# Rescheduling the modulation row sections (g1 and g2) among the gate and output projections, with a new staging buffer for g2, moved waits, and a new order in the weight-piece ring

A Trainium2 kernel in raw Bass, reviewed for correctness before it was run.

## The reference

~~~python
import jax, jax.numpy as jnp
from jax import lax
import numpy as np
D_MODEL = 1024
BATCH = 1
SEQ = 128
DEPTH = 1
DEC_BATCH = 1
DEC_SEQ = 256
PAST_LEN = 128
GRID_W = 64
FOURIER_WIDTH = D_MODEL
N_FOURIER_GROUPS = 8
FOURIER_GROUP_DIM = FOURIER_WIDTH // N_FOURIER_GROUPS
N_RET_HEADS = D_MODEL // 256
RET_HEAD_DIM = 128
RET_WIDTH = N_RET_HEADS * RET_HEAD_DIM
CHUNK = 128
IN_WIDTH = FOURIER_WIDTH + 4 * RET_WIDTH + 2 * D_MODEL
N_EXPERTS = 64
N_EXPERT_GROUPS = 8
TOPK_GROUPS = 4
TOP_K = 8
EXPERT_DIM = 256
SHARED_DIM = 256
ROUTED_SCALE = 2.5
ROPE_BASE = 10000.0
EPS = 1e-6
kernel_name = 'hybrid_fnet_retention_moe_diffusion_step'
def _rmsnorm(x, g):
    xf = x.astype(jnp.float32)
    y = xf * lax.rsqrt(jnp.mean(xf * xf, axis=-1, keepdims=True) + EPS)
    return (y * g.astype(jnp.float32)).astype(x.dtype)
def _grid_rope(length):
    rows = length // GRID_W
    r = jnp.repeat(jnp.arange(rows, dtype=jnp.float32), GRID_W)
    col = jnp.tile(jnp.arange(GRID_W, dtype=jnp.float32), rows)
    nf = RET_HEAD_DIM // 4
    inv = ROPE_BASE ** (-jnp.arange(nf, dtype=jnp.float32) / nf)
    ar = r[:, None] * inv[None]
    ac = col[:, None] * inv[None]
    ang = jnp.concatenate([ar, ar, ac, ac], axis=-1)[:, None, :]
    return jnp.cos(ang), jnp.sin(ang)
def _apply_rope(x, cos, sin):
    nf = RET_HEAD_DIM // 4
    xs = x.reshape(*x.shape[:-1], 2, 2, nf)
    rot = jnp.stack([-xs[..., 1, :], xs[..., 0, :]], axis=-2).reshape(x.shape)
    return x * cos + rot * sin
def _retention_scan(q, k, v, log_gamma, s0, include_diag):
    b, length, h, dk = q.shape
    dv = v.shape[-1]
    n = length // CHUNK
    qc = q.reshape(b, n, CHUNK, h, dk)
    kc = k.reshape(b, n, CHUNK, h, dk)
    vc = v.reshape(b, n, CHUNK, h, dv)
    pos = jnp.arange(CHUNK, dtype=jnp.float32)
    diff = pos[:, None] - pos[None, :]
    allowed = (diff >= 0) if include_diag else (diff > 0)
    decay = jnp.where(allowed[None], jnp.exp(log_gamma[:, None, None] * jnp.where(allowed, diff, 0.0)[None]), 0.0)
    scores = jnp.einsum('bnihd,bnjhd->bnhij', qc, kc) * decay[None, None]
    intra = jnp.einsum('bnhij,bnjhe->bnihe', scores, vc)
    k_w = jnp.exp(log_gamma[:, None] * (CHUNK - 1.0 - pos)[None])
    kv = jnp.einsum('bnjhd,hj,bnjhe->nbhde', kc, k_w, vc)
    g_chunk = jnp.exp(log_gamma * CHUNK)[None, :, None, None]
    def step(s, kv_n):
        return g_chunk * s + kv_n, s
    s_final, s_prev = lax.scan(step, s0, kv)
    q_w = jnp.exp(log_gamma[:, None] * (pos + 1.0)[None])
    cross = jnp.einsum('bnihd,hi,nbhde->bnihe', qc, q_w, s_prev)
    return (intra + cross).reshape(b, length, h, dv), s_final
def _parallel_mixer(h, s0_f, s0_b, rope, w_in, decay_f, decay_b, gn_g, w_four, w_ret, w_o):
    b, length, _ = h.shape
    proj = h @ w_in
    cuts = [FOURIER_WIDTH, FOURIER_WIDTH + RET_WIDTH, FOURIER_WIDTH + 2 * RET_WIDTH,
            FOURIER_WIDTH + 3 * RET_WIDTH, FOURIER_WIDTH + 4 * RET_WIDTH,
            FOURIER_WIDTH + 4 * RET_WIDTH + D_MODEL]
    u_f, q, k, v, g, gate_f, gate_r = jnp.split(proj, cuts, axis=-1)
    uf = u_f.reshape(b, length, N_FOURIER_GROUPS, FOURIER_GROUP_DIM).astype(jnp.float32)
    f_mix = jnp.fft.fftn(uf, axes=(1, 3), norm='ortho').real
    f_out = f_mix.reshape(b, length, FOURIER_WIDTH).astype(h.dtype) @ w_four
    q = q.reshape(b, length, N_RET_HEADS, RET_HEAD_DIM).astype(jnp.float32)
    k = k.reshape(b, length, N_RET_HEADS, RET_HEAD_DIM).astype(jnp.float32)
    v = v.reshape(b, length, N_RET_HEADS, RET_HEAD_DIM).astype(jnp.float32)
    if rope is not None:
        cos, sin = rope
        q = _apply_rope(q, cos, sin)
        k = _apply_rope(k, cos, sin)
    q = q * (RET_HEAD_DIM ** -0.5)
    lg_f = jax.nn.log_sigmoid(decay_f.astype(jnp.float32))
    lg_b = jax.nn.log_sigmoid(decay_b.astype(jnp.float32))
    o_f, s_f = _retention_scan(q, k, v, lg_f, s0_f.astype(jnp.float32), True)
    o_b, s_b = _retention_scan(q[:, ::-1], k[:, ::-1], v[:, ::-1], lg_b, s0_b.astype(jnp.float32), False)
    o = o_f + o_b[:, ::-1]
    mu = jnp.mean(o, axis=-1, keepdims=True)
    var = jnp.mean(jnp.square(o - mu), axis=-1, keepdims=True)
    o = ((o - mu) * lax.rsqrt(var + EPS)).reshape(b, length, RET_WIDTH) * gn_g.astype(jnp.float32)
    r_out = (o.astype(h.dtype) * jax.nn.silu(g)) @ w_ret
    merged = jax.nn.sigmoid(gate_f) * f_out + jax.nn.sigmoid(gate_r) * r_out
    return merged @ w_o, s_f, s_b
def _moe(h, w_router, router_bias, we_g, we_u, we_d, ws_g, ws_u, ws_d):
    b, length, d = h.shape
    t = h.reshape(b * length, d)
    scores = jax.nn.sigmoid((t @ w_router).astype(jnp.float32))
    biased = scores + router_bias.astype(jnp.float32)
    per_group = N_EXPERTS // N_EXPERT_GROUPS
    grouped = biased.reshape(-1, N_EXPERT_GROUPS, per_group)
    group_score = jnp.sum(lax.top_k(grouped, 2)[0], axis=-1)
    _, g_idx = lax.top_k(group_score, TOPK_GROUPS)
    g_mask = jnp.sum(jax.nn.one_hot(g_idx, N_EXPERT_GROUPS, dtype=jnp.float32), axis=1) > 0
    e_mask = jnp.repeat(g_mask, per_group, axis=-1)
    _, idx = lax.top_k(jnp.where(e_mask, biased, -jnp.inf), TOP_K)
    w = jnp.take_along_axis(scores, idx, axis=-1)
    w = w / jnp.sum(w, axis=-1, keepdims=True) * ROUTED_SCALE
    combine = jnp.einsum('tk,tke->te', w, jax.nn.one_hot(idx, N_EXPERTS, dtype=jnp.float32)).astype(h.dtype)
    hid = jax.nn.silu(jnp.einsum('td,edf->tef', t, we_g)) * jnp.einsum('td,edf->tef', t, we_u)
    routed = jnp.einsum('tef,efd->td', hid * combine[..., None], we_d)
    shared = (jax.nn.silu(t @ ws_g) * (t @ ws_u)) @ ws_d
    return (routed + shared).reshape(b, length, d)
def _trunk_layer(x, cond, s0_f, s0_b, rope, w_ada, b_ada, norm1_g, norm2_g, w_in, decay_f, decay_b, gn_g,
                 w_four, w_ret, w_o, w_router, router_bias, we_g, we_u, we_d, ws_g, ws_u, ws_d):
    mod = jax.nn.silu(cond) @ w_ada + b_ada
    sh1, sc1, g1, sh2, sc2, g2 = jnp.split(mod[:, None, :], 6, axis=-1)
    h = _rmsnorm(x, norm1_g) * (1.0 + sc1) + sh1
    mix, s_f, s_b = _parallel_mixer(h, s0_f, s0_b, rope, w_in, decay_f, decay_b, gn_g, w_four, w_ret, w_o)
    x = x + g1 * mix
    h = _rmsnorm(x, norm2_g) * (1.0 + sc2) + sh2
    x = x + g2 * _moe(h, w_router, router_bias, we_g, we_u, we_d, ws_g, ws_u, ws_d)
    return x, s_f, s_b
def setup_inputs(seed: int = 0) -> dict:
    key = jax.random.key(seed)
    ks = jax.random.split(key, 32)
    f32 = jnp.float32
    n = lambda i, shape, s: jax.random.normal(ks[i], shape, f32) * s
    gam = 1.0 - 2.0 ** (-5.0 - jnp.arange(N_RET_HEADS, dtype=f32))
    decay0 = jnp.log(gam) - jnp.log1p(-gam)
    st_shape = (DEC_BATCH, DEPTH, N_RET_HEADS, RET_HEAD_DIM, RET_HEAD_DIM)
    return {
        'x_prompt': n(0, (BATCH, SEQ, D_MODEL), 1.0),
        'x_sample': n(1, (DEC_BATCH, DEC_SEQ, D_MODEL), 1.0),
        'state_ret_fwd': n(2, st_shape, 0.5),
        'state_ret_bwd': n(3, st_shape, 0.5),
        'c': n(4, (DEC_BATCH, D_MODEL), 1.0),
        'c_ctx': n(5, (D_MODEL,), 1.0),
        'w_ada': n(6, (DEPTH, D_MODEL, 6 * D_MODEL), 0.5 * D_MODEL ** -0.5),
        'b_ada': n(7, (DEPTH, 6 * D_MODEL), 0.02),
        'norm1_g': 1.0 + n(8, (DEPTH, D_MODEL), 0.01),
        'norm2_g': 1.0 + n(9, (DEPTH, D_MODEL), 0.01),
        'w_in': n(10, (DEPTH, D_MODEL, IN_WIDTH), D_MODEL ** -0.5),
        'ret_decay_fwd': decay0[None] + n(11, (DEPTH, N_RET_HEADS), 0.01),
        'ret_decay_bwd': decay0[None] + n(12, (DEPTH, N_RET_HEADS), 0.01),
        'ret_gn_g': 1.0 + n(13, (DEPTH, RET_WIDTH), 0.01),
        'w_four_out': n(14, (DEPTH, FOURIER_WIDTH, D_MODEL), FOURIER_WIDTH ** -0.5),
        'w_ret_out': n(15, (DEPTH, RET_WIDTH, D_MODEL), RET_WIDTH ** -0.5),
        'w_out': n(16, (DEPTH, D_MODEL, D_MODEL), D_MODEL ** -0.5),
        'w_router': n(17, (DEPTH, D_MODEL, N_EXPERTS), D_MODEL ** -0.5),
        'router_bias': n(18, (DEPTH, N_EXPERTS), 0.01),
        'w_exp_gate': n(19, (DEPTH, N_EXPERTS, D_MODEL, EXPERT_DIM), D_MODEL ** -0.5),
        'w_exp_up': n(20, (DEPTH, N_EXPERTS, D_MODEL, EXPERT_DIM), D_MODEL ** -0.5),
        'w_exp_down': n(21, (DEPTH, N_EXPERTS, EXPERT_DIM, D_MODEL), EXPERT_DIM ** -0.5),
        'w_shared_gate': n(22, (DEPTH, D_MODEL, SHARED_DIM), D_MODEL ** -0.5),
        'w_shared_up': n(23, (DEPTH, D_MODEL, SHARED_DIM), D_MODEL ** -0.5),
        'w_shared_down': n(24, (DEPTH, SHARED_DIM, D_MODEL), SHARED_DIM ** -0.5),
        'final_norm_g': 1.0 + n(25, (D_MODEL,), 0.01),
    }
def reference(x_prompt, x_sample, state_ret_fwd, state_ret_bwd, c, c_ctx, w_ada, b_ada, norm1_g, norm2_g,
              w_in, ret_decay_fwd, ret_decay_bwd, ret_gn_g, w_four_out, w_ret_out, w_out, w_router, router_bias,
              w_exp_gate, w_exp_up, w_exp_down, w_shared_gate, w_shared_up, w_shared_down, final_norm_g):
    rope = _grid_rope(x_sample.shape[1])
    zeros = jnp.zeros((x_prompt.shape[0], N_RET_HEADS, RET_HEAD_DIM, RET_HEAD_DIM), jnp.float32)
    xc = x_prompt
    xs = x_sample
    new_f = []
    new_b = []
    for layer in range(DEPTH):
        lw = (w_ada[layer], b_ada[layer], norm1_g[layer], norm2_g[layer], w_in[layer], ret_decay_fwd[layer],
              ret_decay_bwd[layer], ret_gn_g[layer], w_four_out[layer], w_ret_out[layer], w_out[layer],
              w_router[layer], router_bias[layer], w_exp_gate[layer], w_exp_up[layer], w_exp_down[layer],
              w_shared_gate[layer], w_shared_up[layer], w_shared_down[layer])
        xc, s_f, s_b = _trunk_layer(xc, c_ctx[None, :], zeros, zeros, None, *lw)
        new_f.append(s_f)
        new_b.append(s_b)
        xs, _, _ = _trunk_layer(xs, c, state_ret_fwd[:, layer], state_ret_bwd[:, layer], rope, *lw)
    y_prompt = _rmsnorm(xc, final_norm_g)
    y_sample = _rmsnorm(xs, final_norm_g)
    new_state_fwd = jnp.stack(new_f, axis=1)
    new_state_bwd = jnp.stack(new_b, axis=1)
    return (y_prompt, y_sample, new_state_fwd, new_state_bwd)
_drawn_inputs = setup_inputs
def setup_inputs(seed=0):
    import zlib
    import numpy as np
    out = dict(_drawn_inputs(seed))
    spreads = {}
    factors = {'state_ret_fwd': 5.785,
     'state_ret_bwd': 4.86,
     'norm1_g': 5.297,
     'norm2_g': 3.075,
     'ret_gn_g': 6.639,
     'final_norm_g': 5.604}
    for name, (base, spread) in spreads.items():
        noise = np.random.default_rng([zlib.crc32(name.encode()), seed]).standard_normal(out[name].shape)
        drawn = base * np.exp(spread * noise) if base else spread * noise
        out[name] = __import__('jax').numpy.asarray(drawn.astype(out[name].dtype))
    for name, factor in factors.items():
        out[name] = (out[name] * factor).astype(out[name].dtype)
    return out
~~~

## The kernel before

This version passed the check below.

Parts that the change does not touch are left out, as marked.

~~~python
import numpy as np
import concourse.bass as bass
from concourse import mybir
from concourse.alu_op_type import AluOpType as ALU
from contextlib import ExitStack
F32 = mybir.dt.float32
BF16 = mybir.dt.bfloat16
I32 = mybir.dt.int32
ACT = mybir.ActivationFunctionType
AX = mybir.AxisListType
P = 128
D = 1024
KC = D // P
CTX, LAT = 128, 256
T = CTX + LAT
TT = T // P
HC, HL = CTX // 2 + 1, LAT // 2 + 1
HALF = HL + HC
H = 4
RW = H * P
G = 8
E = 64
EG = 8
TOPG = 4
ED = 256
SLOTS = 64
PAIRS = E // 2
FSLOTS = 32
DUOS = 3
LAST = PAIRS + DUOS
FURTHER = 40
EPS = 1e-6
ROUTED_SCALE = 2.5
GRID_W = 64
ROPE_BASE = 10000.0
BIG = 3.0e38
CELL = 2048
PIECE = 2 * CELL
NPIECE_SLOTS = 6
NSLOT = 4
EXPERT = 3 * CELL
NOVER = (T - SLOTS) // FSLOTS
KEEP = 4
ROW = D + E
BANKS = 8
def constants():
# ... lines 47 to 49 left out
    parts["ident_pair"] = np.tile(np.eye(E), (P // E, 1))
# ... lines 51 to 68 left out
    parts["before"] = (a(P)[:, None] < a(P)[None]).astype(float)
    parts["item"] = np.tile(a(P)[None], (P, 1))
    parts["token"] = np.tile(a(T)[None] - T, (P, 1))
    parts["tie"] = np.tile((a(EG)[None] < a(EG)[:, None]).astype(float).reshape(1, -1), (P, 1))
    parts["over"] = np.tile((SLOTS + FSLOTS * a(NOVER))[None], (P, 1))
    p = a(P)
    cols = [p + 1, p + 1 + P, LAT - p, LAT - P - p, CTX - 1 - p, p,
            p % SLOTS + 1, p % FSLOTS + 1, p, p % 32 == 0, p % 32 == 1, 0 * p + 1,
            *[np.where(p // FSLOTS % 2 == h, p % FSLOTS + 1, 1e6) for h in range(2)]]
    parts["cols"] = np.stack([np.asarray(c, float) for c in cols], 1)
    at, out, n = {}, [], 0
    for k in ["ident", "cols"] + [k for k in parts if k not in ("ident", "cols")]:
        v = parts[k]
        at[k] = (n, n + v.shape[1])
        n += v.shape[1]
        out.append(v.astype(np.float32))
    return np.concatenate(out, 1), at
def distances():
    delta = np.arange(3 * P)[None] - P - np.arange(P)[:, None]
    return np.concatenate([np.maximum(delta, 0), np.maximum(-delta, 0)], 1).astype(np.float32)
CONST_AT = constants()[1]
NCONST = max(b for _, b in CONST_AT.values())
NFIRST = CONST_AT["cols"][1]
PIECES = ["ada2", "ada3", "win0", "ada0", "ada1", "win1", "win2", "win3", "win4", "win5", "win6", "four0", "ada4", "ada5",
          "win7", "four1", "ada8", "ada9", "win8", "ada6", "ret", "ada7", "win9", "ada10", "ada11", "out0", "out1"]
PIECE_AT = {name: n for n, name in enumerate(PIECES)}
def psum_tiles():
    out = []
    h1 = [(f"h1T{k}", "M" if k % 2 else "N") for k in range(KC)]
    out.extend([("cols1", "V"), ("sc10", "V")] + h1 + [("sc1t0", "V"), ("sc11", "V"), ("sc1t1", "V")])
    out.extend([("u00", "A"), ("sh10", "V"), ("sh11", "V"), ("u01", "A"), ("sh1t0", "V"), ("sh1t1", "V"), ("u02", "A"),
                ("ush", "V"), ("u10", "A"), ("ushT", "V"), ("u11", "A"), ("u12", "A")])
    for j in range(4):
        out.extend([(f"pos{2 * j}", "V"), (f"pos{2 * j + 1}", "A")])
        if j:
            out.extend([(f"ce{j - 1}", "V"), (f"co{j - 1}", "A")])
    for n, eng in (("q", "V"), ("k", "V"), ("v", "A"), ("sw", "A")):
        out.append((f"{n}0", eng))
        if n == "q":
            out.extend([("ce3", "V"), ("co3", "A")])
        out.extend((f"{n}{t}", eng) for t in range(1, TT))
    for t in range(TT):
        out.extend([(f"qT{t}", "A"), (f"kT{t}", "V")])
    out.extend([("state0", "A"), ("state1", "A"), ("sc_ctx", "V")])
    out.extend((f"sc_lat{h}", "V") for h in range(H))
    out.append(("o0", "V"))
    for t in (1, 2):
        out.extend([(f"o{t}", "V"), (f"cross_f{t}", "V"), (f"cross_b{t}", "V")])
    for m in range(KC):
        out.extend([(f"gf{m}", "A"), (f"fo{m}", "V")])
        if m == 5:
            out.extend((f"retT{t}", "V") for t in range(TT))
        if m == 6:
            out.append(("g1s", "V"))
    for m in range(KC):
        out.extend([(f"gr{m}", "A"), (f"ro{m}", "V")])
        if m in (1, 5):
            out.append(("sc2s" if m == 1 else "sh2s", "V"))
    def turned(t):
        return [(f"h2T{t}0", "A"), (f"h2T{t}1", "V")]
    def back(t):
        return [(f"back{t}0", "A"), (f"back{t}1", "V")]
    out.extend([("mix00", "V"), ("g2s", "V"), ("mix01", "V"), ("mix10", "V"), ("mix11", "V")])
    out.extend(turned(0) + [("mix20", "V")] + turned(1) + back(0) + [("logitsT0", "A"), ("mix21", "V")])
    out.extend(back(1) + [("logitsT1", "A"), ("sgu0", "S"), ("logits0", "A"), ("logits1", "A")] + turned(2))
    out.extend([("logitsT2", "A"), ("sgu1", "S"), ("logits2", "A")] + back(2) + [("sgu2", "S")])
    out.extend([("rank", "V"), ("count", "V"), ("shT0", "A"), ("rankT", "A"), ("shT1", "A"), ("slots0", "V"), ("slots1", "V"),
                ("start", "V"), ("shT2", "A"), ("sd00", "V"), ("sd01", "V"), ("items", "V"), ("shift", "V"), ("sd10", "V"),
                ("rank_f", "V"), ("expert_f", "V"), ("sd11", "V"), ("tokens0a", "A"), ("tokens0b", "A"), ("sd20", "V"), ("sd21", "V")])
    return out
TILES = psum_tiles()
TILE_AT = {name: n for n, (name, _) in enumerate(TILES)}
TURN = {}
for _n, (_name, _eng) in enumerate(TILES):
    TURN[_name] = sum(e == _eng for _, e in TILES[:_n + 1])
LAST_READ = {f"ada{i}": f"{name}{i % 2}" for name, i0 in (("sh1", 0), ("sc1", 2)) for i in (i0, i0 + 1)}
LAST_READ |= {f"ada{i}": f"{name}s" for name, i0 in (("g1", 4), ("sh2", 6), ("sc2", 8), ("g2", 10)) for i in (i0, i0 + 1)}
LAST_READ |= {"win0": "ush", "win1": "u12", "win2": "q2", "win3": "k2", "win4": "v2", "win5": "sw2", "win6": "gf3",
              "four0": "fo3", "win7": "gf7", "four1": "fo7", "win8": "gr3", "win9": "gr7", "ret": "ro7",
              "out0": "mix20", "out1": "mix21"}
def trunk_kernel(nc, A, outs, consts, dists):
    y_prompt, y_sample, new_f, new_b = outs
    ctx = ExitStack()
    with ctx:
        def sb(name, shape, dt=F32):
            return ctx.enter_context(nc.sbuf_tensor(name, shape, dt))
        ring = sb("ring", [P, NSLOT * EXPERT])
        C = sb("consts_sb", [P, NCONST])
        x = sb("x", [P, TT, D])
        hT = sb("hT", [P, KC, T])
        U = sb("U", [P, 3072])
        Fm = sb("Fm", [P, 3072])
        VG = sb("VG", [P, 3072])
        QK = sb("QK", [P, 3072])
        DT = sb("DT", [P, H, 3 * P])
        MB = sb("MB", [P, 1024])
        S0 = sb("S0", [P, 2, H, P])
        AB = sb("AB", [P, 2, 768])
# ... lines 167 to 178 left out
        ps = [ctx.enter_context(nc.psum_tensor(f"bank{i}", [P, 512], F32)) for i in range(BANKS)]
        mod_rows = nc.dram_tensor("mod_rows", [4, 2, D], F32, kind="Internal").ap()
        h2_rows = nc.dram_tensor("h2_rows", [T, ROW], F32, kind="Internal").ap()
        sems = {}
        def sem(name):
            if name not in sems:
                sems[name] = ctx.enter_context(nc.semaphore(name))
# ... lines 186 to 227 left out
        gain_in2 = small[:, 272:280]
        scale_in2 = small[:, 280:288]
        shift_in2 = small[:, 288:296]
        x_turn = [a.rearrange("p (k q) -> p k q", k=KC) for a in (MB[:, :], AB[:, :, :].rearrange("p a b -> p (a b)")[:, 0:D], MB[:, :])]
        def rows_of(buf, at):
            return buf[:, at:at + 2048].rearrange("p (c n) -> p c n", c=2)
        DTf = DT[:, :, :].rearrange("p h n -> p (h n)")
        S0f = S0[:, :, :, :].rearrange("p a h e -> p (a h e)")
        wr = DTf[:, 1024:1536].rearrange("p (k e) -> p k e", k=KC)
        dist = MB[:, 0:768]
        tmpg = S0f[:, 0:2 * T].rearrange("p (b t) -> p b t", b=2)
        state_sb = MB[:, :].rearrange("p (d h e) -> p d h e", d=2, h=H)
        shT_sb = MB[:, 0:768].rearrange("p (t j q) -> p t j q", t=TT, j=2)
        row_1 = {"sc1": QK[:, 0:1024], "sh1": QK[:, 1024:2048]}
        junk = {1: VG[:, 2048:3072], 2: VG[:, 2048:3072], 3: QK[:, 0:1024]}
        thirds = lambda a: [a[:, n * 512:(n + 1) * 512] for n in range(a.shape[1] // 512)]
        parts_a = thirds(QK[:, 1536:3072]) + [AB1[:, 0:512]]
        parts_b = thirds(AB1[:, 512:1536]) + thirds(DTf[:, 0:1024])
        at = CONST_AT["dft_chan"][0]
        bias = C[0:1, at:at + D]
        SECTION = {
            "g1": (4, parts_a, MB[:, 0:512], bias),
            "sc2": (8, parts_b, MB[:, 512:1024], None),
            "sh2": (6, parts_a, MB[:, 0:512], None),
            "g2": (10, parts_b, MB[:, 512:1024], bias),
        }
        MOD_AT = {"g1": 0, "sc2": 1, "sh2": 2, "g2": 3}
        g1_rows = rows_of(VG, 0)
        g2_rows = rows_of(U, 0)
        HN = [VG[:, 0:1024], VG[:, 1024:2048], VG[:, 2048:3072]]
        sg_w = Fm[:, 0:2048].rearrange("p (k f) -> p k f", k=KC)
        su_w = QK[:, 1024:3072].rearrange("p (k f) -> p k f", k=KC)
        sd_w = [Fm[:, 2048:3072], QK[:, 0:1024]]
        hTf = hT[:, :, :].rearrange("p k t -> p (k t)")
        y_sum = hTf.rearrange("p (t n d) -> p t n d", t=TT, n=2)
        xg = [VG[:, 1920:1920 + ROW], QK[:, 0:ROW]]
        xT = QK[:, 2048:3072].rearrange("p (k s) -> p k s", k=KC)
        sg = VG[:, 0:256]
        hid = VG[:, 256:512]
        hidT = VG[:, 512:768].rearrange("p (j s) -> p j s", j=2)
        picked = VG[:, 768:768 + T]
        slotT = VG[:, 1152:1152 + KEEP * T // 2].bitcast(BF16).rearrange("p (n t) -> p n t", n=KEEP)
        slotT_next = U[:, 2624:2624 + T].bitcast(BF16).rearrange("p (h t) -> p h t", h=2)
        slotT_half = MB[:, 0:2 * T].bitcast(BF16).rearrange("p (n t) -> p n t", n=DUOS + 1)
        expert_of = S0f[:, E:E * (DUOS + 1)].rearrange("p (n e) -> p n e", n=DUOS)
        expert_next = VG[:, 1920 + ROW:1920 + ROW + E]
        y_hi = Fm[:, 0:512].bitcast(BF16)
        y_mid = Fm[:, 512:1024].bitcast(BF16)
        y_lo = Fm[:, 1024:1536].bitcast(BF16)
# ... lines 277 to 280 left out
        R = DTf.rearrange("p (n c e) -> p n c e", n=8, c=TT)
        r_score, r_bias, r_mask, r_rep, r_sel = [R[:, n, :, :] for n in range(5)]
        r_w = S0f[:, E * (DUOS + 1):E * (DUOS + 1 + TT)].rearrange("p (c e) -> p c e", c=TT)
        r_rank = R[:, 6, :, :]
        further_bf = sb("further_bf", [E, 1], BF16)
        rankT = U[0:E, 2048:2048 + T]
        rankT_bf = U[0:E, 2048 + T:2048 + T + T // 2].bitcast(BF16)
        rank_f = MB[:, 768:768 + T // 2].bitcast(BF16)
        expert_f = S0f[:, 0:E]
        logitsT = AB1[:, 1024:1024 + T]
        sel_bf = sb("sel_bf", [P, TT, E], BF16)
# ... lines 292 to 448 left out
        def _(pool):
# ... lines 450 to 485 left out
            store_row("g1")
            load_bias("g2", 5)
            load_rows("g1", g1_rows)
            store_row("sc2")
            load_columns("sc2", scale_2)
            store_row("sh2")
            load_columns("sh2", shift_2)
            store_row("g2")
            computed(pool, "mix21")
            load_rows("g2", g2_rows)
            for t in range(TT):
                emptied(pool, f"back{t}0")
# ... lines 498 to 523 left out
        def _(pe):
# ... lines 525 to 669 left out
            for t in (1, 2):
# ... lines 671 to 677 left out
                for d, name in ((0, "cross_f"), (1, "cross_b")):
# ... lines 679 to 681 left out
                    done(ins)
            def row_of(name):
                _, parts, _, bias = SECTION[name]
                o = bank(f"{name}s")
                pe.wait_ge(sem(f"{name}_weighed"), 4)
                if bias is not None:
                    pe.wait_ge(sem(f"{name}_bias_in"), 16)
                for q in range(4):
                    ins = mm(o[q * 32:(q + 1) * 32, :], cols[:, 11:12].broadcast_to([P, 32]), parts[q], start=True, stop=(bias is None))
                if bias is not None:
                    for q in range(4):
                        ins = mm(o[q * 32:(q + 1) * 32, :], cols[0:1, 11:12].broadcast_to([1, 32]), bias[:, q % 2 * 512:(q % 2 + 1) * 512],
                                 start=False, stop=True)
                done(ins)
            emptied(pe, "ce3")
            for m in range(KC):
                i = m // 4
                if m % 4 == 0:
                    piece_landed(pe, f"win{6 + i}")
                    piece_landed(pe, f"four{i}")
                features(f"gf{m}", piece(f"win{6 + i}").rearrange("p (k n) -> p k n", k=KC), m % 4, hT, KC)
                features(f"fo{m}", piece(f"four{i}").rearrange("p (k n) -> p k n", k=KC), m % 4, fmixT, G)
                if m == 5:
                    for t in range(TT):
                        pe.wait_ge(sem("ret_ready"), t + 1)
                        o = bank(f"retT{t}")
                        for h in range(H):
                            ins = nc.tensor.transpose(o[:, h * P:(h + 1) * P], g_nat[:, t, h * P:(h + 1) * P], ident)
                        done(ins)
                if m == 6:
                    row_of("g1")
            emptied(pe, "retT2")
            for m in range(KC):
                i = m // 4
                if m % 4 == 0:
                    piece_landed(pe, f"win{8 + i}")
                if m == 0:
                    piece_landed(pe, "ret")
                features(f"gr{m}", piece(f"win{8 + i}").rearrange("p (k n) -> p k n", k=KC), m % 4, hT, KC)
                features(f"ro{m}", piece("ret").rearrange("p (k n) -> p k n", k=H), m, retT, H)
                if m in (1, 5):
                    row_of("sc2" if m == 1 else "sh2")
            pe.wait_ge(sem("merged"), KC)
            def mixed(t, parts):
                for n in parts:
                    w = piece(f"out{n}").rearrange("p (k n) -> p k n", k=KC)
                    piece_landed(pe, f"out{n}")
                    o = bank(f"mix{t}{n}")
                    for k in range(KC):
                        ins = mm(o[:, :], mergedT[:, k, t * P:(t + 1) * P], w[:, k, :], start=(k == 0), stop=(k == KC - 1))
                    done(ins)
            def turned_2(t):
                pe.wait_ge(sem("normed2_low"), t + 1)
                for half in range(2):
# ... lines 736 to 757 left out
                done(ins)
            def logits(t):
                emptied(pe, f"logitsT{t}")
                o = bank(f"logits{t}")
                done(mm(o[:, 0:E], logitsT[:, t * P:(t + 1) * P], const("ident_pair"), start=True, stop=True))
            def shared_hidden(t):
                pe.wait_ge(sem("shared_in"), 64)
                o = bank(f"sgu{t}")
                for c, w in enumerate((sg_w, su_w)):
                    for k in range(KC):
                        ins = mm(o[:, c * ED:(c + 1) * ED], hT[:, k, t * P:(t + 1) * P], w[:, k, :], start=(k == 0), stop=(k == KC - 1))
                done(ins)
            def shared_down(t, n):
                emptied(pe, f"shT{t}")
                o = bank(f"sd{t}{n}")
                for j in range(2):
                    ins = mm(o[:, :], shT_sb[:, t, j, :], sd_w[j][:, n * 512:(n + 1) * 512], start=(j == 0), stop=(j == 1))
                done(ins)
            def shared_T(t):
                emptied(pe, f"sgu{t}")
                o = bank(f"shT{t}")
                for j in range(2):
                    ins = nc.tensor.transpose(o[:, j * P:(j + 1) * P], s_hid[t][:, j:ED:2], ident)
                done(ins)
            mixed(0, (0,))
            row_of("g2")
            mixed(0, (1,))
            mixed(1, (0, 1))
            turned_2(0)
            mixed(2, (0,))
            turned_2(1)
            turned_back(0)
            logits_T(0)
            mixed(2, (1,))
            turned_back(1)
            logits_T(1)
            shared_hidden(0)
            logits(0)
            logits(1)
            turned_2(2)
            logits_T(2)
            shared_hidden(1)
            logits(2)
            turned_back(2)
            shared_hidden(2)
            def spread_rows(o, table, at, n, rows):
                m = P // n
                for i in range(n):
                    k = table.shape[0]
                    ins = mm(o[i * m:(i + 1) * m, 0:rows.shape[1]], table[:, at + i:at + i + 1].broadcast_to([k, m]), rows, start=True, stop=True)
                return ins
            def slots_ring(p):
# ... lines 810 to 1018 left out
        def _(act):
# ... lines 1020 to 1059 left out
            for k in range(1, KC, 2):
                nc.scalar.activation(hT[:, k, 0:CTX], hT_scaled[:, k, 0:CTX], ACT.Identity, bias=shift_col[:, k, 0:1])
                nc.scalar.activation(hT[:, k, CTX:T], hT_scaled[:, k, CTX:T], ACT.Identity, bias=shift_col[:, k, 1:2]).then_inc(sem("shifted_A"), 1)
            projected(0, 2)
            for t in range(TT):
# ... lines 1065 to 1095 left out
                emptied_by(nc.scalar.activation(g_nat[:, t, :], o[:, :], ACT.Silu), f"sw{t}")
            for t in range(TT):
                o = tile(f"qT{t}")
                emptied_by(nc.scalar.mul(qT[:, :, t * P:(t + 1) * P], o[:, :].rearrange("p (h t) -> p h t", h=H), float(P) ** -0.5), f"qT{t}")
            for d in range(2):
                o = tile(f"state{d}")
                emptied_by(nc.scalar.copy(state_sb[:, d, :, :], o[:, :].rearrange("p (h e) -> p h e", h=H)), f"state{d}")
            for t in range(TT):
                act.wait_ge(sem("head_var"), t + 1)
                nc.scalar.activation(hst[:, 3 * t + 1, :], hst[:, 3 * t + 1, :], ACT.Sqrt).then_inc(sem("head_std"), 1)
            for kind in ("gf", "gr"):
                for m in range(KC):
                    n = m + (KC if kind == "gr" else 0)
                    if n >= 2:
                        emptied(act, f"{'fo' if n - 2 < KC else 'ro'}{(n - 2) % KC}")
                    o = tile(f"{kind}{m}")
                    emptied_by(nc.scalar.activation(tmpg[:, m % 2, :], o[:, 0:T], ACT.Sigmoid), f"{kind}{m}")
            def squares(t):
                act.wait_ge(sem("x1_ready"), t + 1)
                nc.scalar.activation(junk[2], x[:, t, :], ACT.Square, accum_out=ssq[:, t:t + 1]).then_inc(sem("ssq2"), 1)
                act.wait_ge(sem("var2"), t + 1)
                nc.scalar.activation(rstd[:, t:t + 1], rstd[:, t:t + 1], ACT.Sqrt).then_inc(sem("std2"), 1)
                act.wait_ge(sem("rstd2"), t + 1)
                if t == 0:
                    act.wait_ge(sem("g2_stored"), 16)
                if t == 2:
                    computed(act, "h2T01")
                src = x[:, t, :].rearrange("p (q k) -> p k q", k=KC)[:, 4:KC, :]
                nc.scalar.mul(x_turn[t][:, 4:KC, :], src, rstd[:, t:t + 1]).then_inc(sem("normed2_high"), 1)
            def turned_2(t):
                o = tile(f"h2T{t}0")
                c = 0 if t == 0 else 1
                for k in range(4):
                    ins = nc.scalar.activation(hT[:, k, t * P:(t + 1) * P], o[:, k * P:(k + 1) * P], ACT.Identity,
                                               bias=shift_2[:, c, k:k + 1], scale=scale_2[:, c, k:k + 1])
                emptied_by(ins, f"h2T{t}0")
            def turned_back(t):
                o = tile(f"back{t}0")
                emptied_by(nc.scalar.copy(HN[t][:, 0:512], o[:, :]), f"back{t}0")
            def logits_T(t):
                o = tile(f"logitsT{t}")
                emptied_by(nc.scalar.copy(logitsT[:, t * P:(t + 1) * P], o[:, 0:P]), f"logitsT{t}")
            def scores(t):
                o = tile(f"logits{t}")
                emptied_by(nc.scalar.activation(r_score[:, t, :], o[:, 0:E], ACT.Sigmoid), f"logits{t}")
            def shared_silu(t):
                o = tile(f"sgu{t}")
                if t:
                    emptied(act, f"sgu{t - 1}")
# ... lines 1145 to 1228 left out
        def _(dve):
# ... lines 1230 to 1236 left out
            def tile(name):
                dve.wait_ge(sem("tile_done"), TILE_AT[name] + 1)
                return ps[TILE_AT[name] % BANKS]
            def emptied_by(ins, name):
                assert TURN[name] == turns[0] + 1, name
                turns[0] += 1
                ins.then_inc(sem("emptied_V"), 1)
            def weighed(name, j, c):
                i, parts, _, _ = SECTION[name]
                w = piece(f"ada{i + j}").rearrange("p (k n) -> p k n", k=KC)
                part = parts[2 * c + j]
                piece_landed(dve, f"ada{i + j}")
                link(v.tensor_scalar(part, w[:, 0, :], condr[:, 0, c:c + 1], None, ALU.mult))
                for k in range(1, KC):
                    ins = v.scalar_tensor_tensor(part, w[:, k, :], condr[:, k, c:c + 1], part, ALU.mult, ALU.add)
                    if k < KC - 1:
                        link(ins)
                ins.then_inc(sem(f"{name}_weighed"), 1)
            def row_of(name):
                o = tile(f"{name}s")
                if name == "g1":
                    dve.wait_ge(sem("states_written"), 32)
                if name == "sh2":
                    dve.wait_ge(sem("g1_stored"), 16)
                if name == "g2":
                    dve.wait_ge(sem("sc2_stored"), 16)
                emptied_by(v.tensor_copy(SECTION[name][2], o[:, :]), f"{name}s")
            dve.wait_ge(sem("ssq1"), TT)
            v.tensor_scalar(rstd, ssq, 1.0 / D, EPS, ALU.mult, ALU.add).then_inc(sem("var1"), 1)
            dve.wait_ge(sem("std1"), 1)
            v.reciprocal(rstd, rstd).then_inc(sem("rstd1"), 1)
            dve.wait_ge(sem("rstd1"), 1)
            for t in range(2):
                v.tensor_scalar(x_hat[:, t, :], x[:, t, :], rstd[:, t:t + 1], None, ALU.mult).then_inc(sem("x_normed_V"), 1)
            def row_1_copy(name, j):
                o = tile(f"{name}{j}")
                emptied_by(v.tensor_copy(row_1[name][:, j * 512:(j + 1) * 512], o[:, :]), f"{name}{j}")
            def quarters(o, n):
                return o[:, 0:n * P].rearrange("p (k q r) -> p k r q", k=n, q=4)[:, :, 0:2, :]
            def columns_of(name, j, out, base):
                o = tile(f"{name}t{j}")
                some = slice(4 * j, 4 * j + 4)
                emptied_by(v.tensor_reduce(out[:, some, :], quarters(o, 4), AX.X, ALU.add), f"{name}t{j}")
                dve.wait_ge(sem("emptied_V"), turns[0])
                return v.tensor_tensor(out[:, some, :], out[:, some, :], base[:, some].unsqueeze(2).broadcast_to([P, 4, 2]), ALU.add)
            o = tile("cols1")
            emptied_by(v.tensor_copy(small[:, 216:240], o[:, 0:3 * KC]), "cols1")
            dve.wait_ge(sem("emptied_V"), turns[0])
            v.tensor_scalar(scale_in, scale_in, 1.0, None, ALU.add).then_inc(sem("vectors_ready"), 1)
            dve.wait_ge(sem("vectors_ready"), 1)
# ... lines 1287 to 1426 left out
                mean, var, rs = hst[:, 3 * t, :], hst[:, 3 * t + 1, :], hst[:, 3 * t + 2, :]
                link(v.tensor_reduce(mean, hn(ow), AX.X, ALU.add))
                link(v.tensor_scalar(mean, mean, 1.0 / P, None, ALU.mult))
                link(v.tensor_tensor(hn(ow), hn(ow), spread4(mean), ALU.subtract))
                link(v.tensor_tensor(sq, ow, ow, ALU.mult))
                link(v.tensor_reduce(var, hn(sq), AX.X, ALU.add))
                v.tensor_scalar(var, var, 1.0 / P, EPS, ALU.mult, ALU.add).then_inc(sem("head_var"), 1)
                dve.wait_ge(sem("head_std"), t + 1)
                link(v.reciprocal(rs, var))
                link(v.tensor_tensor(hn(ow), hn(ow), spread4(rs), ALU.mult))
                if t == 0:
                    emptied(dve, "sw2")
                v.tensor_tensor(g_nat[:, t, :], g_nat[:, t, :], ow, ALU.mult).then_inc(sem("ret_ready"), 1)
                dve.wait_ge(sem("ret_ready"), t + 1)
            for m in range(KC):
                o = tile(f"fo{m}")
                dve.wait_ge(sem("emptied_A"), TURN[f"gf{m}"])
                ins = v.tensor_tensor(mergedT[:, m, :], o[:, 0:T], tmpg[:, m % 2, :], ALU.mult)
                emptied_by(ins, f"fo{m}")
                if m == 5:
                    dve.wait_ge(sem("gn_in"), 16)
                    for t in range(TT):
                        o = tile(f"retT{t}")
                        emptied_by(v.tensor_tensor(retT[:, :, t * P:(t + 1) * P], hn(o[:, :]), spread4(gn_col), ALU.mult), f"retT{t}")
                if m == 6:
                    row_of("g1")
                weighed("g1" if m < 4 else "sc2", m % 4 // 2, m % 2)
            for m in range(KC):
                o = tile(f"ro{m}")
                dve.wait_ge(sem("emptied_A"), TURN[f"gr{m}"])
                ins = v.tensor_tensor(work[:, 0:T], o[:, 0:T], tmpg[:, m % 2, :], ALU.mult)
                emptied_by(ins, f"ro{m}")
                dve.wait_ge(sem("emptied_V"), turns[0])
                v.tensor_tensor(mergedT[:, m, :], mergedT[:, m, :], work[:, 0:T], ALU.add).then_inc(sem("merged"), 1)
                dve.wait_ge(sem("merged"), m + 1)
                if m in (1, 5):
                    row_of("sc2" if m == 1 else "sh2")
                if m < 2:
                    weighed("sh2", m, 0)
                    weighed("sh2", m, 1)
                if m == 4:
                    weighed("g2", 0, 0)
                    weighed("g2", 0, 1)
                if m in (5, 6):
                    weighed("g2", 1, m - 5)
            def mixed(t, n):
                cut = slice(n * 512, (n + 1) * 512)
                o = tile(f"mix{t}{n}")
                ins = v.tensor_tensor(work[:, 0:512], o[:, :], g1_rows[:, 0 if t == 0 else 1, cut], ALU.mult)
                emptied_by(ins, f"mix{t}{n}")
                dve.wait_ge(sem("emptied_V"), turns[0])
                ins = v.tensor_tensor(x[:, t, cut], x[:, t, cut], work[:, 0:512], ALU.add)
                if n:
                    ins.then_inc(sem("x1_ready"), 1)
                    dve.wait_ge(sem("x1_ready"), t + 1)
                else:
                    link(ins)
            def norm_2(t):
                dve.wait_ge(sem("ssq2"), t + 1)
                r = rstd[:, t:t + 1]
                v.tensor_scalar(r, ssq[:, t:t + 1], 1.0 / D, EPS, ALU.mult, ALU.add).then_inc(sem("var2"), 1)
                dve.wait_ge(sem("std2"), t + 1)
                v.reciprocal(r, r).then_inc(sem("rstd2"), 1)
                dve.wait_ge(sem("rstd2"), t + 1)
                if t == 0:
                    dve.wait_ge(sem("g2_stored"), 16)
                if t == 2:
                    computed(dve, "h2T00")
                src = x[:, t, :].rearrange("p (q k) -> p k q", k=KC)[:, 0:4, :]
                v.tensor_scalar(x_turn[t][:, 0:4, :], src, r, None, ALU.mult).then_inc(sem("normed2_low"), 1)
            def turned_2(t):
                o = tile(f"h2T{t}1")
                c = 0 if t == 0 else 1
                for k in range(4):
                    ins = v.tensor_scalar(hT[:, 4 + k, t * P:(t + 1) * P], o[:, k * P:(k + 1) * P],
                                          scale_2[:, c, 4 + k:5 + k], shift_2[:, c, 4 + k:5 + k], ALU.mult, ALU.add)
                emptied_by(ins, f"h2T{t}1")
            def turned_back(t):
                o = tile(f"back{t}1")
                emptied_by(v.tensor_copy(HN[t][:, 512:1024], o[:, :]), f"back{t}1")
            dve.wait_ge(sem("g1_rows_in"), 16)
            mixed(0, 0)
            row_of("g2")
            by_k = lambda a: a.unsqueeze(1).broadcast_to([P, 2, KC])
            dve.wait_ge(sem("columns2_in"), 48)
            dve.wait_ge(sem("sc2_columns"), 16)
            dve.wait_ge(sem("sh2_columns"), 16)
            link(v.tensor_tensor(scale_2, scale_2, by_k(scale_in2), ALU.add))
            link(v.scalar_tensor_tensor(scale_2, scale_2, 1.0, by_k(gain_in2), ALU.add, ALU.mult))
            v.tensor_tensor(shift_2, shift_2, by_k(shift_in2), ALU.add).then_inc(sem("modulation2"), 1)
            mixed(0, 1)
            norm_2(0)
            mixed(1, 0)
            mixed(1, 1)
            norm_2(1)
            turned_2(0)
            mixed(2, 0)
            turned_2(1)
            turned_back(0)
            mixed(2, 1)
            turned_back(1)
            norm_2(2)
            def choose(lo, hi):
                ts = slice(lo, hi)
                n = hi - lo
                dve.wait_ge(sem("emptied_A"), TURN[f"logits{hi - 1}"])
                link(v.tensor_tensor(r_bias[:, ts, :], r_score[:, ts, :], bias_row[:, :].unsqueeze(1).broadcast_to([P, n, E]), ALU.add))
                m8 = rg[:, 0:192].rearrange("p (t g n) -> p t g n", t=TT, g=EG)[:, ts, :, :]
                for t in range(n):
                    for g in range(EG):
                        ins = v.max(m8[:, t, g, :], r_bias[:, lo + t, g * 8:(g + 1) * 8])
                link(ins)
                gs = rg[:, 192:216].rearrange("p (t g) -> p t g", t=TT)[:, ts, :]
                link(v.tensor_tensor(gs, m8[:, :, :, 0], m8[:, :, :, 1], ALU.add))
                own = gs.unsqueeze(3).broadcast_to([P, n, EG, EG])
                other = gs.unsqueeze(2).broadcast_to([P, n, EG, EG])
                gt = rg[:, 256:448].rearrange("p (t a b) -> p t a b", t=TT, a=EG)[:, ts, :, :]
                eq = rg[:, 512:704].rearrange("p (t a b) -> p t a b", t=TT, a=EG)[:, ts, :, :]
                v.tensor_tensor(gt, other, own, ALU.is_gt)
                link(v.tensor_tensor(eq, other, own, ALU.is_equal))
                link(v.tensor_tensor(eq, eq, const("tie").rearrange("p (a b) -> p a b", a=EG).unsqueeze(1).broadcast_to([P, n, EG, EG]), ALU.mult))
                link(v.tensor_tensor(gt, gt, eq, ALU.add))
                gr = rg[:, 216:240].rearrange("p (t g) -> p t g", t=TT)[:, ts, :]
                link(v.tensor_reduce(gr, gt, AX.X, ALU.add))
                gm = rg[:, 448:472].rearrange("p (t g) -> p t g", t=TT)[:, ts, :]
                link(v.tensor_scalar(gm, gr, float(TOPG), None, ALU.is_lt))
                gp = rg[:, 472:496].rearrange("p (t g) -> p t g", t=TT)[:, ts, :]
                v.tensor_scalar(gp, gm, BIG, -BIG, ALU.mult, ALU.add)
                g4 = lambda a: a[:, ts, :].rearrange("p t (g n) -> p t g n", g=EG)
                over8 = lambda a: a.unsqueeze(3).broadcast_to([P, n, EG, 8])
                link(v.tensor_tensor(g4(r_mask), g4(r_bias), over8(gm), ALU.mult))
                link(v.tensor_tensor(g4(r_mask), g4(r_mask), over8(gp), ALU.add))
                top = rg[:, 704:728].rearrange("p (t n) -> p t n", t=TT)
                for t in range(lo, hi):
                    ins = v.max(top[:, t, :], r_mask[:, t, :])
                link(ins)
                for t in range(lo, hi):
                    ins = v.match_replace(r_rep[:, t, :], top[:, t, :], r_mask[:, t, :], BIG)
                link(ins)
                link(v.tensor_scalar(r_sel[:, ts, :], r_rep[:, ts, :], BIG, None, ALU.is_equal))
                v.tensor_copy(sel_bf[:, ts, :], r_sel[:, ts, :]).then_inc(sem("sel_ready"), 1)
            def weigh(lo, hi):
                ts = slice(lo, hi)
                ws, ws_r = rg[:, 728 + lo:728 + hi], rg[:, 732 + lo:732 + hi]
                link(v.tensor_tensor(r_w[:, ts, :], r_score[:, ts, :], r_sel[:, ts, :], ALU.mult))
                link(v.tensor_reduce(ws, r_w[:, ts, :], AX.X, ALU.add))
                link(v.reciprocal(ws_r, ws))
                over = ws_r.unsqueeze(2).broadcast_to([P, hi - lo, E])
                v.scalar_tensor_tensor(r_w[:, ts, :], r_w[:, ts, :], ROUTED_SCALE, over, ALU.mult, ALU.mult).then_inc(sem("w_ready"), 1)
            def shared_hidden(t):
                o = tile(f"sgu{t}")
                dve.wait_ge(sem("ssilu_ready"), t + 1)
                v.tensor_tensor(s_hid[t], s_silu, o[:, ED:2 * ED], ALU.mult).then_inc(sem("emptied_S"), 1)
            def shared_out(t, n):
                o = tile(f"sd{t}{n}")
                emptied_by(v.tensor_copy(y_sum[:, t, n, :], o[:, :]), f"sd{t}{n}")
            turned_2(2)
            dve.wait_ge(sem("router_in"), 32)
            choose(0, 2)
            shared_hidden(0)
            turned_back(2)
            weigh(0, 2)
            shared_hidden(1)
            choose(2, 3)
            weigh(2, 3)
            def picks(p, k, slotT_k, o_rank, slot_col):
# ... lines 1593 to 1772 left out
_INS = ["x_prompt", "x_sample", "state_ret_fwd", "state_ret_bwd", "c", "c_ctx", "w_ada", "b_ada", "norm1_g", "norm2_g",
# ... lines 1774 to 1776 left out
_OUTS = [(1, CTX, D), (1, LAT, D), (1, 1, H, P, P), (1, 1, H, P, P)]
def kernel(**inputs):
# ... lines 1779 to 1782 left out
    for name in _INS:
        a = np.ascontiguousarray(inputs[name])
        arrays[f"in_{name}"] = a
        args[name] = nc.dram_tensor(f"in_{name}", a.shape, mybir.dt.from_np(a.dtype), kind="ExternalInput").ap()
    table = constants()[0]
    arrays["in_consts"] = table
    consts = nc.dram_tensor("in_consts", table.shape, F32, kind="ExternalInput").ap()
    arrays["in_dists"] = distances()
    dists = nc.dram_tensor("in_dists", (P, 6 * P), F32, kind="ExternalInput").ap()
    outs = [nc.dram_tensor(f"out_{i}", shape, F32, kind="ExternalOutput").ap() for i, shape in enumerate(_OUTS)]
# ... lines 1793 to 1796 left out
~~~

## The change

The change takes work on the second half of the adaptive modulation off the critical path. The g1 row is formed as soon as its weighted parts are complete, at `m == 4` of the first gate loop, so its ring slots free sooner and `win8` can load earlier. The g2 row moves behind the first mix tiles and is staged in `S0f` instead of `MB`, so the second norm no longer waits for the g2 store. The g2 weighing is spread more evenly over the vector engine's steps, and `ada7` is loaded ahead of `ret`.

~~~diff
--- before.py
+++ after.py
@@ -89,9 +89,9 @@
 CONST_AT = constants()[1]
 NCONST = max(b for _, b in CONST_AT.values())
 NFIRST = CONST_AT["cols"][1]
 PIECES = ["ada2", "ada3", "win0", "ada0", "ada1", "win1", "win2", "win3", "win4", "win5", "win6", "four0", "ada4", "ada5",
-          "win7", "four1", "ada8", "ada9", "win8", "ada6", "ret", "ada7", "win9", "ada10", "ada11", "out0", "out1"]
+          "win7", "four1", "ada8", "ada9", "win8", "ada6", "ada7", "ret", "win9", "ada10", "ada11", "out0", "out1"]
 PIECE_AT = {name: n for n, name in enumerate(PIECES)}
 def psum_tiles():
     out = []
     h1 = [(f"h1T{k}", "M" if k % 2 else "N") for k in range(KC)]
@@ -117,9 +117,9 @@
     for m in range(KC):
         out.extend([(f"gf{m}", "A"), (f"fo{m}", "V")])
         if m == 5:
             out.extend((f"retT{t}", "V") for t in range(TT))
-        if m == 6:
+        if m == 4:
             out.append(("g1s", "V"))
     for m in range(KC):
         out.extend([(f"gr{m}", "A"), (f"ro{m}", "V")])
         if m in (1, 5):
@@ -127,9 +127,9 @@
     def turned(t):
         return [(f"h2T{t}0", "A"), (f"h2T{t}1", "V")]
     def back(t):
         return [(f"back{t}0", "A"), (f"back{t}1", "V")]
-    out.extend([("mix00", "V"), ("g2s", "V"), ("mix01", "V"), ("mix10", "V"), ("mix11", "V")])
+    out.extend([("mix00", "V"), ("mix01", "V"), ("mix10", "V"), ("g2s", "V"), ("mix11", "V")])
     out.extend(turned(0) + [("mix20", "V")] + turned(1) + back(0) + [("logitsT0", "A"), ("mix21", "V")])
     out.extend(back(1) + [("logitsT1", "A"), ("sgu0", "S"), ("logits0", "A"), ("logits1", "A")] + turned(2))
     out.extend([("logitsT2", "A"), ("sgu1", "S"), ("logits2", "A")] + back(2) + [("sgu2", "S")])
     out.extend([("rank", "V"), ("count", "V"), ("shT0", "A"), ("rankT", "A"), ("shT1", "A"), ("slots0", "V"), ("slots1", "V"),
@@ -248,9 +248,9 @@
         SECTION = {
             "g1": (4, parts_a, MB[:, 0:512], bias),
             "sc2": (8, parts_b, MB[:, 512:1024], None),
             "sh2": (6, parts_a, MB[:, 0:512], None),
-            "g2": (10, parts_b, MB[:, 512:1024], bias),
+            "g2": (10, parts_b, S0f[:, 0:512], bias),
         }
         MOD_AT = {"g1": 0, "sc2": 1, "sh2": 2, "g2": 3}
         g1_rows = rows_of(VG, 0)
         g2_rows = rows_of(U, 0)
@@ -707,9 +707,9 @@
                         o = bank(f"retT{t}")
                         for h in range(H):
                             ins = nc.tensor.transpose(o[:, h * P:(h + 1) * P], g_nat[:, t, h * P:(h + 1) * P], ident)
                         done(ins)
-                if m == 6:
+                if m == 4:
                     row_of("g1")
             emptied(pe, "retT2")
             for m in range(KC):
                 i = m // 4
@@ -778,12 +778,12 @@
                 o = bank(f"shT{t}")
                 for j in range(2):
                     ins = nc.tensor.transpose(o[:, j * P:(j + 1) * P], s_hid[t][:, j:ED:2], ident)
                 done(ins)
-            mixed(0, (0,))
+            mixed(0, (0, 1))
+            mixed(1, (0,))
             row_of("g2")
-            mixed(0, (1,))
-            mixed(1, (0, 1))
+            mixed(1, (1,))
             turned_2(0)
             mixed(2, (0,))
             turned_2(1)
             turned_back(0)
@@ -1116,9 +1116,9 @@
                 act.wait_ge(sem("var2"), t + 1)
                 nc.scalar.activation(rstd[:, t:t + 1], rstd[:, t:t + 1], ACT.Sqrt).then_inc(sem("std2"), 1)
                 act.wait_ge(sem("rstd2"), t + 1)
                 if t == 0:
-                    act.wait_ge(sem("g2_stored"), 16)
+                    act.wait_ge(sem("sh2_stored"), 16)
                 if t == 2:
                     computed(act, "h2T01")
                 src = x[:, t, :].rearrange("p (q k) -> p k q", k=KC)[:, 4:KC, :]
                 nc.scalar.mul(x_turn[t][:, 4:KC, :], src, rstd[:, t:t + 1]).then_inc(sem("normed2_high"), 1)
@@ -1257,10 +1257,8 @@
                 if name == "g1":
                     dve.wait_ge(sem("states_written"), 32)
                 if name == "sh2":
                     dve.wait_ge(sem("g1_stored"), 16)
-                if name == "g2":
-                    dve.wait_ge(sem("sc2_stored"), 16)
                 emptied_by(v.tensor_copy(SECTION[name][2], o[:, :]), f"{name}s")
             dve.wait_ge(sem("ssq1"), TT)
             v.tensor_scalar(rstd, ssq, 1.0 / D, EPS, ALU.mult, ALU.add).then_inc(sem("var1"), 1)
             dve.wait_ge(sem("std1"), 1)
@@ -1447,9 +1445,9 @@
                     dve.wait_ge(sem("gn_in"), 16)
                     for t in range(TT):
                         o = tile(f"retT{t}")
                         emptied_by(v.tensor_tensor(retT[:, :, t * P:(t + 1) * P], hn(o[:, :]), spread4(gn_col), ALU.mult), f"retT{t}")
-                if m == 6:
+                if m == 4:
                     row_of("g1")
                 weighed("g1" if m < 4 else "sc2", m % 4 // 2, m % 2)
             for m in range(KC):
                 o = tile(f"ro{m}")
@@ -1463,13 +1461,12 @@
                     row_of("sc2" if m == 1 else "sh2")
                 if m < 2:
                     weighed("sh2", m, 0)
                     weighed("sh2", m, 1)
-                if m == 4:
-                    weighed("g2", 0, 0)
-                    weighed("g2", 0, 1)
-                if m in (5, 6):
-                    weighed("g2", 1, m - 5)
+                if m in (4, 5):
+                    weighed("g2", 0, m - 4)
+                if m == 6:
+                    weighed("g2", 1, 0)
             def mixed(t, n):
                 cut = slice(n * 512, (n + 1) * 512)
                 o = tile(f"mix{t}{n}")
                 ins = v.tensor_tensor(work[:, 0:512], o[:, :], g1_rows[:, 0 if t == 0 else 1, cut], ALU.mult)
@@ -1488,9 +1485,9 @@
                 dve.wait_ge(sem("std2"), t + 1)
                 v.reciprocal(r, r).then_inc(sem("rstd2"), 1)
                 dve.wait_ge(sem("rstd2"), t + 1)
                 if t == 0:
-                    dve.wait_ge(sem("g2_stored"), 16)
+                    dve.wait_ge(sem("sh2_stored"), 16)
                 if t == 2:
                     computed(dve, "h2T00")
                 src = x[:, t, :].rearrange("p (q k) -> p k q", k=KC)[:, 0:4, :]
                 v.tensor_scalar(x_turn[t][:, 0:4, :], src, r, None, ALU.mult).then_inc(sem("normed2_low"), 1)
@@ -1505,9 +1502,9 @@
                 o = tile(f"back{t}1")
                 emptied_by(v.tensor_copy(HN[t][:, 512:1024], o[:, :]), f"back{t}1")
             dve.wait_ge(sem("g1_rows_in"), 16)
             mixed(0, 0)
-            row_of("g2")
+            weighed("g2", 1, 1)
             by_k = lambda a: a.unsqueeze(1).broadcast_to([P, 2, KC])
             dve.wait_ge(sem("columns2_in"), 48)
             dve.wait_ge(sem("sc2_columns"), 16)
             dve.wait_ge(sem("sh2_columns"), 16)
@@ -1516,8 +1513,9 @@
             v.tensor_tensor(shift_2, shift_2, by_k(shift_in2), ALU.add).then_inc(sem("modulation2"), 1)
             mixed(0, 1)
             norm_2(0)
             mixed(1, 0)
+            row_of("g2")
             mixed(1, 1)
             norm_2(1)
             turned_2(0)
             mixed(2, 0)
@@ -1564,8 +1562,9 @@
                     ins = v.match_replace(r_rep[:, t, :], top[:, t, :], r_mask[:, t, :], BIG)
                 link(ins)
                 link(v.tensor_scalar(r_sel[:, ts, :], r_rep[:, ts, :], BIG, None, ALU.is_equal))
                 v.tensor_copy(sel_bf[:, ts, :], r_sel[:, ts, :]).then_inc(sem("sel_ready"), 1)
+            dve.wait_ge(sem("g2_stored"), 16)
             def weigh(lo, hi):
                 ts = slice(lo, hi)
                 ws, ws_r = rg[:, 728 + lo:728 + hi], rg[:, 732 + lo:732 + hi]
                 link(v.tensor_tensor(r_w[:, ts, :], r_score[:, ts, :], r_sel[:, ts, :], ALU.mult))
~~~

## The check

The check is the build for the chip, then a run in the instruction-level simulator with its race detector on. The run must end, and the outputs must be finite and agree with the reference within bounds. The ways it can end:

A. it passes
B. a data race: two accesses to the same memory (SBUF, PSUM or DRAM) that nothing orders, a PSUM bank conflict among them
C. a semaphore race: a wait that different increments can meet, or an increment or clear that is not ordered with a wait and can change what the wait sees
D. deadlock or hang: instructions wait on each other for ever, whether the build finds the cycle, the simulator stops, or the run times out
E. NaN or inf turns up in an output or on the way
F. wrong values: finite, but they differ from the reference by more than the check allows
G. a read of memory that was never written or still holds another tile's data, or an access out of bounds
H. the build refuses the kernel: no space, an operand or instruction that the hardware rules do not allow, or a check of the builder such as low-precision accumulation
I. the chip stops the program with an error

## The review, before the run

**PSUM order.** `psum_tiles`, the PE and the DVE all move together. The first loop gives gf4, fo4, g1s, gf5, fo5, retT0..2. The second part gives mix00, mix01, mix10, g2s, mix11. `TURN` and `TILE_AT` are derived from the list, so the `emptied_by` assertion holds.

**Weighing counts.** The four g1 parts are done at DVE m = 0..3, so `g1_weighed >= 4` can be met by m = 4. The g2 parts are (0,0), (0,1), (1,0) at m = 4, 5, 6, then (1,1) after `mixed(0, 0)`. That makes four increments before the PE needs them, after mix10. No cycle found.

**Ring.** With six slots, ada7 (20) replaces win7 (gf7) and ret (21) replaces four1 (fo7). out1 (26) replaces ada7 (sh2s). All of these are reached before the new piece is needed. Expert loads now find `ret` in slot 3. `LAST_READ` has an entry for every final piece, so a lookup covers it.

**MB reuse.** `x_turn[0]` covers both the sh2 and the sc2 row. DVE waits `sc2_columns` and `sh2_columns` before `norm_2(0)`, and those loads must follow their stores. ACT follows through `rstd2`. Safe.

**S0f[:, 0:512].** `tmpg` is last written by ACT at gr7 and last read by DVE at ro7, both before the g2 copy. `r_w` and the expert tables come after the new `g2_stored` wait. Safe.

**parts_b.** It is rewritten for g2 only after sc2s. `r_score`, `logitsT` and `x_turn[1]` are written after g2s is done: DVE's `row_of("g2")` precedes `mixed(1, 1)`, and ACT's writes wait for later tiles. Safe.

**g1 row and VG: the least trustworthy place.** Pool runs `store_row("g1")`, `load_bias("g2", 5)`, `load_rows("g1", g1_rows)`, with `g1_rows = rows_of(VG, 0)`, that is `VG[:, 0:2048]`. VG by its name and size (3072 = 2 × 3 × 512) holds v and `g_nat`. Whichever half `g_nat` occupies, columns 0..2047 reach into it. With `g_nat` in the second half, `VG[:, 1536:2048]` is `g_nat[:, 0, :]`.

The PE reads `g_nat` in the retT transposes at `m == 5`. Before the change, g1s came at m == 6. Then the emptied g1s that the store needs implied that retT0..2 were finished, and the load needed no wait of its own.

Now g1s comes at m == 4. The chain is PE g1s, DVE copy, pool store, pool load into VG. Nothing in it follows retT. After g1s the PE still has gf5 and fo5, 8 matmuls of 384 columns each, and then reads `g_nat`. The store and load can land in that window.

The g2 load carries an explicit `computed(pool, "mix21")`. The shown g1 sequence has no matching wait on retT0 or retT2. The DVE writes of `g_nat` precede its row copy, so only the PE reads are exposed. A DMA write and PE reads of the same bytes without order are what the race detector reports. If it did not, row values would replace retention outputs whenever the load landed before those reads.

The remaining escape is a wait on retT inside `load_rows` or ahead of the store. The old order made such a wait needless, so it is unlikely.

**Other g1 hazards.** MB still waits `states_written`. `load_bias("g2")` follows g1s. `parts_a` is rewritten for sh2 only after DVE has consumed g1s. Safe.

**Numerics and shapes.** Unchanged: same parts, same 32-row groups, same bias.

Chances: A 24%, B 64%, C 2%, D 4%, E 1%, F 3%, G 1%, H 1%, I 0%.

Forecast: B

## The result

The version failed with a data race.

~~~text
RaceCondition: Single-core race (core 0)
WRITE(VG) without proper synchronization with prior op READ(VG) which is PE instruction #446, but this WRITE is only synchronized with PE instructions through #429. The current op is SDMA packets on SWDGE queue 0 (qPoolDynamic) engines 0,1,2,3,4,5,6,7,8,9,10,11,12,13,14,15 (#19 on engine 0).
Prior Instruction I-1960 :  PE Matmult wait:S[emptied_V]>=43 out=[dt.float32@bank6_set:[[512, 128], [1, 128]]] in=[dt.float32@consts_sb_set:[[2334, 128], [1, 128]], dt.float32@VG_set+1536:[[3072, 128], [1, 128]]] start_tensor_calc=True stop_tensor_calc=True is_transpose=True tile_size=(128, 128) tile_position=(0, 0) 
Current Instruction I-1092 :  PL DMACopy wait:S[g1_stored]>=16 out=[dt.float32@VG_set:[[3072, 128], [1, 2048]]] in=[dt.float32@mod_rows_set:[[0, 128], [1, 2048]]] queue=qPoolDynamic mode=Copy oob_is_err=True cce_op=AluOpType.bypass single_packet=False ant_dge_precooked=False  update:S[g1_rows_in]+=16
~~~

## The repair

A later version passed the same check. Against the failing version:

~~~diff
--- before.py
+++ after.py
@@ -479,18 +479,19 @@
             emptied(pool, "state1")
             pool.dma_start(new_f[0, 0].rearrange("h d e -> d h e"), state_sb[:, 0, :, :]).then_inc(sem("states_written"), 16)
             pool.dma_start(new_b[0, 0].rearrange("h d e -> d h e"), state_sb[:, 1, :, :]).then_inc(sem("states_written"), 16)
             load_bias("g1", 2)
             emptied(pool, "sc_lat3")
             pool.dma_start(wr, A["w_router"].rearrange("o (p k) e -> (o p) k e", p=P)).then_inc(sem("router_in"), 16)
             pool.wait_ge(sem("states_written"), 32)
             store_row("g1")
             load_bias("g2", 5)
+            computed(pool, "retT2")
             load_rows("g1", g1_rows)
             store_row("sc2")
             load_columns("sc2", scale_2)
             store_row("sh2")
             load_columns("sh2", shift_2)
             store_row("g2")
             computed(pool, "mix21")
             load_rows("g2", g2_rows)
             for t in range(TT):
~~~

## Why

**The fault.** The change moves the g1 row from `m == 6` to `m == 4` in three places: `psum_tiles`, the PE loop and the DVE loop. The Pool sequence `store_row("g1")`, `load_bias("g2", 5)`, `load_rows("g1", g1_rows)` stays as it was. The load's target is `g1_rows = rows_of(VG, 0)`, which is `VG[:, 0:2048]`. Part of that range still holds `g_nat`, which the PE reads at `m == 5` in the `retT` transposes.

**The tiles.** Counting `psum_tiles()` in the failing version gives 73 tiles before `gf0`. So `gf4` is 81, `fo4` 82, `g1s` 83, `gf5` 84, `fo5` 85 and `retT0` 86. 86 mod 8 is 6, the `bank6` of the message.

The tile eight places earlier is 78, `fo2`, and its `TURN` among the "V" tiles counts out to 43. That fits the message's `S[emptied_V]>=43`. The input `VG_set+1536`, written to column 0 of the bank, is therefore `g_nat[:, 0, 0:P]`, the first transpose of `retT0`.

**The order of events.** The load is reached through PE `g1s`, the DVE row copy, Pool's store and `wait:S[g1_stored]>=16`. Every PE instruction known to be finished is thus at or before the end of `g1s`.

The tool says "only synchronized with PE instructions through #429" and names #446 as the reader. If `features` issues one matmul per k, `gf5` and `fo5` take 8 each, #430 to #445, and the first `retT0` transpose is #446. The body of `features` is left out, but the count fits exactly.

The load writes columns 0 to 2047. The transposes of `retT0` read columns 1536 to 2047, so those four transposes overlap it. If `g_nat` runs on by 512 columns per `t`, `retT1` and `retT2` read from column 2048 up and are not hit.

**Why it passed before.** In program order the PE ran `retT0` to `retT2` at `m == 5` and `g1s` at `m == 6`. Matmuls complete in program order, so a finished `g1s` implied that the transposes were finished. The store needed that tile, so the load inherited the ordering without a wait of its own.

**The repair.** It adds one line, `computed(pool, "retT2")`, ahead of `load_rows("g1", g1_rows)`. The definition of `computed` is left out. From its use it waits until the PE has finished that tile. By PE order this covers all the transposes, so the load is issued only after the last read of `g_nat`.

This is a real cure, not a silenced check: the missing edge now exists. Waiting on `retT0` alone should cover the bytes the load writes (not run). The placement also leaves the store and the `g2` bias load free to run early.

**Unrelated lines.** The repair leaves everything else untouched, and that version passes. So the swap of `ada7` and `ret`, the staging of g2 in `S0f[:, 0:512]`, the later `g2s`, the new `sh2_stored` and `g2_stored` waits and the respread `weighed("g2", ...)` calls are not the cause.

**Not settled.** The run stopped at the detector, so it does not show whether the transposes after #446 would have read changed bytes.

## On a chip

Harm is possible: nothing in the code orders the load against the `retT0` transposes, and the Trainium skill ("Trainium Architecture — The Big Picture") calls unsynchronised concurrent access to the same memory a real hazard. If the load landed first, g1 modulation values would replace the prompt's gated retention and `y_prompt` would be silently wrong. Whether the timing allows it is not shown: a store, a bias load and a row load stand against 16 matmuls.

## The review in hindsight

The review forecast B and named the place. The deciding step was to ask what the old order had given for free: "Before the change, g1s came at m == 6. Then the emptied g1s that the store needs implied that retT0..2 were finished, and the load needed no wait of its own." It then followed the new chain, "PE g1s, DVE copy, pool store, pool load into VG. Nothing in it follows retT."

The definition of `g_nat` is left out. The review covered this by noting that a range of 2048 columns out of 3072 reaches into either half. Its guess of `VG[:, 1536:2048]` for `g_nat[:, 0, :]` fits the start the tool printed, `VG_set+1536`; the message shows 128 columns of it.

It also separated the DVE writes, which precede the row copy, from the exposed PE reads. It named the remaining escape, a hidden wait on `retT`, and judged it unlikely because the old order made it needless. The repair adds just such a wait. No real flaw shows.

## What to carry to other kernels

When an instruction moves earlier in an in-order engine's stream, list every consumer of its completion, including later DMAs in other queues. For each one, ask which neighbouring instructions its wait used to cover. If the moved instruction now precedes a reader of a buffer that the consumer overwrites, the consumer needs a wait on that reader's completion, unless another wait already orders the two. Compare column ranges of the shared buffer, not view names: here `g1_rows` and `g_nat` are two views of `VG`.
